# A change to a kernel

A Trainium2 kernel in raw Bass. Each change is traced through the code before it is run; then its result is given, and at the end why.

## The inputs

From the reference program:

~~~python
D_MODEL = 1024
BATCH = 1
SEQ = 256
DEPTH = 1
MEM_LEN = 256
ROPE_THETA = 500000.0
EPS = 1e-6
NEG = -1e30
Q_BLOCK = 128
N_BRANCH = 3
BRANCH_WIDTH = 512
A_HEADS = 8
A_HEAD_DIM = 64
A_ROT = A_HEAD_DIM // 4
IDX_HEADS = 8
IDX_DIM = 64
IDX_ROT = IDX_DIM // 4
TOPK_MAX = 256
B_HEADS = 8
B_NOPE = 64
B_ROPE = 32
B_VDIM = 64
B_QK = B_NOPE + B_ROPE
B_Q_RANK = 384
B_KV_RANK = 256
M_HEADS = 4
M_HEAD_DIM = 128
SPLITS = (
    A_HEADS * A_HEAD_DIM,
    A_HEADS * A_HEAD_DIM,
    A_HEADS * A_HEAD_DIM,
    IDX_HEADS * IDX_DIM,
    IDX_DIM,
    IDX_HEADS,
    BRANCH_WIDTH,
    B_Q_RANK,
    B_KV_RANK,
    B_ROPE,
    BRANCH_WIDTH,
    M_HEADS * M_HEAD_DIM,
    BRANCH_WIDTH,
    N_BRANCH * D_MODEL,
)
D_IN = (4 * A_HEADS * A_HEAD_DIM + IDX_DIM + IDX_HEADS + BRANCH_WIDTH
        + B_Q_RANK + B_KV_RANK + B_ROPE + BRANCH_WIDTH
        + M_HEADS * M_HEAD_DIM + BRANCH_WIDTH + N_BRANCH * D_MODEL)
CHUNK = 64
DA_HEADS = 4
DA_QK_DIM = D_MODEL // 16
def setup_inputs(seed=0):
    out = dict(first_inputs(seed))
    for name, value in second_inputs(seed + 1).items():
        if name != "x":
            out[name + "_2"] = value
    return out
def setup_inputs(seed=0):
    import zlib
    import numpy as np
    out = dict(_drawn_inputs(seed))
    spreads = {}
    factors = {'g_qn_a': 4.446,
     'g_kn_a': 7.616,
     'g_cq': 5.809,
     'g_ckv': 5.054,
     'g_qn_b': 5.232,
     'g_kn_b': 5.168,
     'g_mem': 8.0,
     'g_qn_m': 6.777,
     'g_kn_m': 7.871,
     'da_out_norm_2': 2.77,
     'norm_cross_2': 8.0,
     'norm_mem_2': 4.029,
     'cross_q_norm_2': 8.0,
     'cross_k_norm_2': 5.317,
     'b_group_2': 28.64,
     'b_expert_2': 29.377,
     'gla_out_norm_2': 4.15,
     'norm_ffn_2': 8.0}
    for name, (base, spread) in spreads.items():
        noise = np.random.default_rng([zlib.crc32(name.encode()), seed]).standard_normal(out[name].shape)
        drawn = base * np.exp(spread * noise) if base else spread * noise
        out[name] = __import__('jax').numpy.asarray(drawn.astype(out[name].dtype))
    for name, factor in factors.items():
        out[name] = (out[name] * factor).astype(out[name].dtype)
    return out
~~~

## The kernel

This version passes the check below. Parts that the changes do not touch are left out, as marked.

~~~python
import math
from contextlib import ExitStack
import numpy as np
import concourse.bass as bass
from concourse import mybir
F32 = mybir.dt.float32
I32 = mybir.dt.int32
BF16 = mybir.dt.bfloat16
U32 = mybir.dt.uint32
ALU = mybir.AluOpType
ACT = mybir.ActivationFunctionType
AX_X = mybir.AxisListType.X
P = 128
D = 1024
S = 256
TT = S // P
KD = D // P
# ... lines 18 to 29 left out
GROUPS = N_EXPERTS // GROUP
# ... lines 31 to 33 left out
RING = 4
STREAM = 10
IN_QA, IN_KI, IN_ZA, IN_CQ, IN_CKV, IN_ZB, IN_QM, IN_ZM, IN_GATES = 0, 2048, 2120, 2632, 3016, 3304, 3816, 4328, 4840
PJ_QA, PJ_KA, PJ_VA, PJ_QI, PJ_KI, PJ_WI, PJ_CKV, PJ_KR, PJ_CQ, PJ_QM, PJ_W = 0, 512, 1024, 1536, 2048, 2112, 2120, 2376, 2408, 2792, 3304
GC_NORM, GC_MEM, GC_MIX, GC_CROSS, GC_MEM2, GC_CQ, GC_CKV, GC_GATEB, GC_FFN, GC_N = 0, 8, 16, 24, 32, 40, 43, 45, 47, 55
GB_A, GB_B, GB_M, GB_DA, GB_DAO, GB_GLAO, GB_X, GB_ROUTE, GB_LAM, GB_N = 0, 128, 320, 576, 704, 832, 960, 1472, 1508, 1764
def two_block_layer(nc, A, out):
    ctx = ExitStack()
    with ctx:
        def sb(name, cols, dt=F32, parts=P):
            return ctx.enter_context(nc.sbuf_tensor(name, [parts, cols], dt))
        def sem(name):
            return ctx.enter_context(nc.semaphore(name))
# ... lines 47 to 56 left out
        XT = BIG2[:, 3328:5376]
        R1 = sb("R1", TT * D)
        R2 = sb("R2", KD * S)
        R4 = sb("R4", 1536)
        R5 = sb("R5", 4096)
# ... lines 62 to 66 left out
        before = sb("before", P, BF16)
# ... lines 68 to 84 left out
        SM, EX = SME[:, 0:1024], SME[:, 1024:2048]
# ... lines 86 to 90 left out
        RS = sb("RS", 32)
        SMALL = sb("SMALL", 80)
# ... lines 93 to 100 left out
        XT3, R2T = kt(XT[:, :], KD), kt(R2[:, :], KD)
        PJ3 = PJ[:, 0:TT * PJ_W].rearrange("p (t n) -> p t n", t=TT)
        QB = R4[:, :].rearrange("p (t n) -> p t n", t=TT)
        KB = R2[:, 0:1536].rearrange("p (t h d) -> p t h d", t=TT, h=8)
# ... lines 105 to 120 left out
        LZ, LA, LG_, LSUM = (T[:, i * 512:(i + 1) * 512] for T in (SM, EX) for i in range(2))
# ... lines 122 to 127 left out
        TH = [R3[:, h * 1024:(h + 1) * 1024] for h in range(2)]
# ... lines 129 to 143 left out
        R_den, R_full = rt(492, TT), rt(494, 1)
        R_gate, R_over = rt(496, TT, 32), rt(560, TT, 32)
        SELH = rt(624, TT, 16).bitcast(BF16)
        R_rs = SMALL[:, 76:78]
        M_xt = kt(R1[:, 0:1024], KD)
# ... lines 149 to 154 stand in the diff
        AUX = [ctx.enter_context(nc.psum_tensor(f"AUX{i}", [P, 512], F32)) for i in range(4)]
        SB0, TB, OB = 0, 2, 3
        slot_landed = [sem(f"slot_landed{i}") for i in range(RING)]
        gains_landed = sem("gains_landed")
        small_landed = sem("small_landed")
# ... lines 160 to 181 left out
        kb_joined = sem("kb_joined")
        pads_cleared = sem("pads_cleared")
        relu_used = sem("relu_used")
        masked = sem("masked")
        exped = sem("exped")
# ... lines 187 to 192 stand in the diff
        decay_e = sem("decay_e")
        gla_products = sem("gla_products")
        gla_padded = sem("gla_padded")
        mix_ready = sem("mix_ready")
        router_scaled = sem("router_scaled")
# ... lines 198 to 242 left out
        chunks = [
# ... lines 244 to 280 left out
        for h in range(2):
            chunks.append((f"wcq{h}", 512, [(0, cols(A["w_cq_2"][0], h * 512, h * 512 + 512))]))
        for h in range(2):
            chunks.append((f"wco{h}", 512, [(0, cols(A["w_co_2"][0], h * 512, h * 512 + 512))]))
        chunk_at = {name: c for c, (name, _, _) in enumerate(chunks)}
        landed_value, seen = [], [0] * RING
        for c, (_, _, parts) in enumerate(chunks):
            seen[c % RING] += 16 * len(parts)
            landed_value.append(seen[c % RING])
        def slot_of(name):
            c = chunk_at[name]
            width = chunks[c][1]
            k = SLOT // width
            return slots[c % RING][:, 0:k * width].rearrange("p (k n) -> p k n", k=k)
        acc_no, aux_no, aux_uses, last_job = {}, {}, [0] * 4, {}
        def wait_full(eng, key):
            if key in acc_no:
                n = acc_no[key]
                eng.wait_ge(acc_full[n % 2], n // 2 + 1)
                return ACC[n % 2]
# ... lines 301 to 306 stand in the diff
                eng.wait_ge(acc_free[n % 2], n // 2 + 1)
            else:
                b, n = aux_no[key]
                eng.wait_ge(aux_free[b], n + 1)
        def free_sem(key):
            return acc_free[acc_no[key] % 2] if key in acc_no else aux_free[aux_no[key][0]]
        units = {
            "A": [(t, h) for h in range(4) for t in range(TT)],
            "B": [(t, h) for h in range(4) for t in range(TT)],
            "M": [(None, h) for h in range(4)],
# ... lines 317 to 319 left out
        scales = {"A": 64 ** -0.5, "B": 96 ** -0.5, "M": 128 ** -0.5, "DA": 64 ** -0.5, "C": 256 ** -0.5}
        first_unit, n_units = {}, 0
        for name in ("A", "B", "M", "DA", "C"):
            first_unit[name] = n_units
            n_units += len(units[name])
        def keys_of(t):
            return P if t == 0 else S
# ... lines 327 to 376 left out
        def _(pe):
            def acc(key):
                n = len(acc_no)
                acc_no[key] = n
                if n >= 2:
                    pe.wait_ge(acc_free[n % 2], n // 2)
                return ACC[n % 2], acc_full[n % 2]
# ... lines 384 to 390 left out
            def wait_chunk(name):
                c = chunk_at[name]
                pe.wait_ge(slot_landed[c % RING], landed_value[c])
# ... lines 394 to 415 left out
            def project_t(name, rhs, tiles=4, m=P, after=None, k=KD, a=0, key=None):
                wait_chunk(name)
                bank, full = acc(key or name)
                w = slot_of(name)
                for j in range(tiles):
                    for i in range(k):
                        mm = nc.tensor.matmul(bank[0:m, j * S:(j + 1) * S], w[:, i, a + j * P:a + j * P + m],
                                              rhs[:, i, :], start=(i == 0), stop=(i == k - 1))
                        if (j, i) == (tiles - 1, k - 1):
                            mm.then_inc(full, 1)
                        if after:
                            after(j * k + i + 1, tiles * k)
                last_job[name] = key or name
# ... lines 429 to 462 left out
            def attend(name, a=0, b=None):
                score, value, dims = branches[name]
                U = len(units[name])
                for s in range(a, U + 3 if b is None else b):
# ... lines 467 to 487 left out
                    if s >= 3:
                        u = first_unit[name] + s - 3
                        t, h = units[name][s - 3]
                        nk = keys_of(t)
                        wait_drained(pe, ("T", u))
                        bank, full = aux(OB, ("O", u))
                        p = buf(PT, u)
                        for d in range(dims):
                            for j in range(nk // P):
                                first, last = j == 0, j == nk // P - 1
                                if name == "DA":
                                    mm = nc.tensor.matmul(bank[:, 0:P], p[:, j * P:(j + 1) * P], value(j, h, d),
                                                          start=first, stop=last)
                                elif name in ("A", "B"):
                                    for i in range(2):
                                        mm = nc.tensor.matmul(bank[64 * i:64 * i + 64, i * P:(i + 1) * P],
                                                              value(j, h, d)[:, 64 * i:64 * i + 64],
                                                              p[:, j * 256 + i * P:j * 256 + (i + 1) * P],
                                                              start=first, stop=last)
                                else:
# ... lines 508 to 513 stand in the diff
                    if done == begin + 1:
                        for key in ready:
                            wait_drained(pe, key)
                    upto = a + (b - a) * max(done - begin, 0) // (total - begin)
                    while at[0] < upto:
                        attend(name, at[0], at[0] + 1)
                        at[0] += 1
                return after
# ... lines 522 to 529 left out
            branches = {
                "A": (padded_score, lambda j, h, d: PJ3[:, j, PJ_VA + P * h:PJ_VA + P * h + P], 1),
                "B": (plain_score(lambda t, h, i: QBT[0:96, 2 * h + i, t * P:(t + 1) * P],
# ... lines 533 to 584 left out
            project("ka", XT3)
            project("va", XT3)
            project_t("za", XT3)
# ... lines 588 to 592 left out
            project_t("zb", XT3, after=spread("A", 0, 11, begin=7, ready=tiles + ["va"]))
            project("qm", XT3)
            pe.wait_ge(roped, 2)
            for t in range(TT):
                for g in range(2):
                    turn(g, ("qb", t, g))
# ... lines 599 to 625 stand in the diff
            pe.wait_ge(mem2_landed, 16)
            for t in range(TT):
                for g in range(2):
                    turn(2 * t + g, ("mem2", t, g))
            def merged_half(i):
# ... lines 631 to 636 left out
            project("ckv0", R2T, after=lambda done, total: turn_rows("x1", 1) if done == total - 3 else None)
            wait_turned("x1")
            project_t("gr", XT3, tiles=1, m=16)
            project_t("gqk", XT3)
            wait_drained(pe, "gr")
            bank, full = acc("gate_z")
            for h in range(2):
                mm = nc.tensor.matmul(bank[:, h * S:(h + 1) * S], GW[:, h * P:(h + 1) * P], GRT[:, :],
# ... lines 645 to 737 left out
            def start_sum(t, last):
                wait_drained(pe, last)
# ... lines 740 to 800 left out
            for head in range(4):
                if head < 3:
                    attend("C", 4 + head, 5 + head)
                wait_drained(pe, ("O", first_unit["C"] + head))
# ... lines 805 to 837 left out
            def expert_rows(bank, g, kind, done):
# ... lines 839 to 845 left out
                mm.then_inc(done, 1)
            for g in range(GROUPS):
# ... lines 848 to 877 left out
                for h in range(2):
                    pe.wait_ge(moe_out[h], g + 1)
                    for t in range(TT):
                        last = g == GROUPS - 1
# ... lines 882 to 887 left out
            with pe.If(fullest > CAP):
# ... lines 889 to 897 left out
                with pe.Fori(0, N_EXPERTS) as e:
                    for s in range(3):
                        pe.wait_ge(all_landed[s], e * 16 + 16)
                    for t in range(TT):
# ... lines 902 to 913 left out
                        for k in range(4):
                            for h in range(2):
                                mm = nc.tensor.matmul(ACC[t][:, h * 512:(h + 1) * 512], M_hidt[:, k, :],
# ... lines 917 to 920 left out
        def _(sp):
            sp.dma_start(R1v, rows(A["mem"])).then_inc(mem_landed, 16)
            for dst, src in gains:
                sp.dma_start(dst, src).then_inc(gains_landed, 16)
            sp.dma_start(pos_i[:, :], A["positions"][0].rearrange("(t p) -> p t", p=P),
# ... lines 926 to 932 stand in the diff
                    if c == 0:
                        sp.dma_start(dst[:, 0:4, :], src[:, 0:4, :]).then_inc(first_landed, 16)
                        dst, src = dst[:, 4:KD, :], src[:, 4:KD, :]
                    sp.dma_start(dst, src).then_inc(slot_landed[c % RING], 16)
                if c == 0:
                    sp.dma_start(X3, rows(A["x"])).then_inc(x_landed, 16)
                if c == RING - 1:
# ... lines 940 to 946 stand in the diff
            for name, a, b in (("w_group_2", 32, 36), ("w_expert_2", 0, 32)):
                sp.dma_start(kt(WR, KD)[:, :, a:b], A[name][0].rearrange("(k p) n -> p k n", p=P)).then_inc(router_landed, 16)
            for g in range(GROUPS):
                for kind, w in enumerate((WG, WU, WD)):
                    for e in range(GROUP):
                        n = load_no(g, kind, e)
                        if n in (2, 3):
                            wait_full(sp, last_job[f"wcq{n - 2}"])
                        elif n == 4:
                            wait_full(sp, ("S", first_unit["C"] + 3))
                            wait_full(sp, ("T", first_unit["C"] + 3))
                        elif n in (6, 7):
                            sp.wait_ge(x3_done, n - 4)
                        elif n == 9:
                            wait_full(sp, ("x3", 1, 1))
                            sp.wait_ge(rows_scaled, 2)
                        elif n >= STREAM:
                            before_g, before_kind = (n - STREAM) // GROUP // 3, (n - STREAM) // GROUP % 3
                            sp.wait_ge((moe_gate, moe_up, moe_down[1])[before_kind], before_g + 1)
                        if (g, kind) != (GROUPS - 1, 2):
                            sp.dma_start(stream[n % STREAM], w[g * GROUP + e].rearrange("(p k) n -> p (k n)", p=P)).then_inc(
# ... lines 968 to 974 left out
            sp.wait_ge(flag_ready, 1)
            fullest = sp.value_load(FLAG[0:1, 0:1])
            with sp.If(fullest > CAP):
                sp.wait_ge(moe_down[1], GROUPS)
                for w, dst, landed in ((WG, all_gates[0], 0), (WU, all_gates[1], 1), (WD, all_down, 2)):
                    sp.dma_start(dst, w[0].rearrange("(p k) n -> p k n", p=P)).then_inc(all_landed[landed], 16)
                with sp.Fori(1, N_EXPERTS) as e:
                    srcs = [w[bass.ds(e, 1), :, :].rearrange("e (p k) n -> p (e k) n", p=P) for w in (WG, WU, WD)]
                    sp.wait_ge(all_gate, e * 2)
                    sp.dma_start(all_gates[0], srcs[0]).then_inc(all_landed[0], 16)
                    sp.dma_start(all_gates[1], srcs[1]).then_inc(all_landed[1], 16)
                    sp.wait_ge(all_added, e * 2)
                    sp.dma_start(all_down, srcs[2]).then_inc(all_landed[2], 16)
            for h in range(2):
                for t in range(TT):
                    sp.wait_ge(out_ready[t], h + 1)
                    sp.dma_start(out[0, t * P:(t + 1) * P, h * 512:(h + 1) * 512],
                                 OUT[:, t, h * 512:(h + 1) * 512]).then_inc(stored, 16)
            sp.wait_ge(stored, 32 * TT)
        @block.gpsimd
        def _(pool):
            steps = [0]
            def link(ins):
                steps[0] += 1
                ins.then_inc(pool_steps, 1)
                pool.wait_ge(pool_steps, steps[0])
# ... lines 1001 to 1044 left out
            for t in range(TT):
                for i in range(2):
                    last = g.tensor_copy(EX[:, t * P + 64 * i:t * P + 64 * i + 64], PJ3[:, t, PJ_KI:PJ_KI + 64])
            last.then_inc(roped, 1)
            wait_drained(pool, "ukv0")
            wait_drained(pool, "ukv1")
            for t in range(TT):
                g.tensor_copy(KB[:, t, :, 0:64], KNB[:, t, :, :])
                last = g.tensor_copy(KB[:, t, :, 64:96],
                                     PJ3[:, t, PJ_KR:PJ_KR + 32].unsqueeze(1).broadcast_to([P, 8, 32]))
            last.then_inc(kb_joined, 1)
            pool.wait_ge(heads_normed, 3)
            for t in range(TT):
                rope(heads(QB, t, 0, 8, 96), t, 64, 16, 1, 8)
                rope(KB[:, t, :, :], t, 64, 16, 1, 8)
            g.memset(SMALL[:, 72:73], 0.0).then_inc(roped, 1)
            pool.wait_ge(heads_normed, 4)
# ... lines 1062 to 1067 stand in the diff
            g.memset(ATT, 0.0)
            link(g.memset(causal[:, 128:256], 0.0))
            g.memset(causal[0:64, 192:256], NEG).then_inc(pads_cleared, 1)
            wait_full(pool, ("x1", 1, 1))
            wait_full(pool, ("x1", 1, 0))
            g.memset(ZT[:, :], 0.0).then_inc(pads_cleared, 1)
# ... lines 1074 to 1087 left out
        def _(act):
            a_ = nc.scalar
            steps = [0]
            def link(ins):
                steps[0] += 1
                ins.then_inc(act_steps, 1)
                act.wait_ge(act_steps, steps[0])
            def square_rows(n, src, junk, ready, tiles=range(TT)):
                for r in ready:
                    wait_drained(act, r) if r in acc_no else act.wait_ge(*r)
                for t in tiles:
                    last = a_.activation(junk[:, t, :], src[:, t, :], ACT.Square, scale=D ** -0.5,
                                         accum_out=SMALL[:, 64 + t:65 + t])
                last.then_inc(rows_squared, 1)
            sq_calls = [0]
            def square_heads(src, dst, w):
# ... lines 1104 to 1106 left out
                a_.activation(dst, src, ACT.Square, scale=w ** -0.5).then_inc(squares_ready, 1)
            def drain(key, pairs):
                bank = wait_full(act, key)
                for dst, src in pairs:
                    last = a_.activation(dst, src(bank), ACT.Copy)
                last.then_inc(free_sem(key), 1)
            def by_token(T3, c, width=512):
                return [(T3[:, t, c:c + width], lambda b, t=t: b[:, t * 512:t * 512 + width]) for t in range(TT)]
            def drain_turned(key, dst, n, rows_=P):
                t = key[1]
                drain(key, [(dst[0:rows_, :, t * P:(t + 1) * P],
                             lambda b: b[0:rows_, 0:n * P].rearrange("p (k q) -> p k q", k=n))])
            def drain_padded(key, dst):
# ... lines 1120 to 1123 left out
            def soften(name, a=0, b=None):
                U = len(units[name])
                for s in range(a, U + 2 if b is None else b):
                    if s < U:
# ... lines 1128 to 1131 left out
                        for i in range(2):
                            last = a_.activation(e[:, i, :], e[:, i, :], ACT.Exp, bias=stat(u, 0)[:, i:i + 1],
                                                 accum_out=stat(u, 1)[:, i:i + 1])
                        last.then_inc(exped, 1)
                    if s >= 2:
# ... lines 1137 to 1140 left out
                        if u >= 2:
                            wait_full(act, ("O", u - 2))
                        a_.activation(buf(PT, u)[:, 0:n], bank[:, 0:n], ACT.Copy).then_inc(free_sem(("T", u)), 1)
# ... lines 1144 to 1148 left out
            a_.activation(trig[:, 128:192], trig[:, 64:128], ACT.Sin).then_inc(trig_ready, 1)
            def drain_mem(key, c):
                bank = wait_full(act, key)
                for t in range(TT):
                    last = a_.activation(R1v[:, t, c:c + 512], bank[:, t * 512:(t + 1) * 512], ACT.Copy,
                                         scale=SMALL[:, 74 + t:75 + t])
                last.then_inc(free_sem(key), 1)
# ... lines 1156 to 1164 left out
            for t in range(TT):
                for j, (c, w) in enumerate(((PJ_CQ, 384), (PJ_CKV, 256))):
                    junk = ((SM[:, 0:384], SM[:, 384:640]), (SM[:, 640:1024], EX[:, 768:1024]))[t][j]
                    last = a_.activation(junk, PJ3[:, t, c:c + w], ACT.Square, scale=w ** -0.5,
                                         accum_out=SMALL[:, 68 + 2 * t + j:69 + 2 * t + j])
            last.then_inc(rows_squared, 1)
# ... lines 1171 to 1186 left out
            for n in range(8):
# ... lines 1188 to 1191 left out
                a_.activation(buf(SM, n)[:, 0:2 * nk], bank[:, 0:2 * nk], ACT.Relu).then_inc(free_sem(("dots", n)), 1)
# ... lines 1193 to 1197 left out
            def tanh_of(key, dst, cols_=lambda b: b[:, :], done=None):
                bank = wait_full(act, key)
                a_.activation(dst, cols_(bank), ACT.Tanh, scale=0.5).then_inc(done or tanh_ready, 1)
            tanh_of("za", ZT[:, 0:1024])
# ... lines 1202 to 1205 left out
            tanh_of("zb", ZT[:, 1024:2048])
# ... lines 1207 to 1209 left out
            for t in range(TT):
                for h in range(2):
                    drain_turned(("qb", t, h), QBT[:, 4 * h:4 * h + 4, :], 4, 96)
                    drain_turned(("kb", t, h), KBT[:, 4 * h:4 * h + 4, :], 4, 96)
            soften("B")
            tanh_of("zm", ZT[:, 2048:3072])
            for t in range(TT):
# ... lines 1217 to 1232 stand in the diff
            act.wait_ge(mem2_scaled, 1)
            square_rows(3, X3, ZTv, ["wout0", "wout1"])
            def drain_mem2(key, T3, c):
                bank = wait_full(act, key)
                for t in range(TT):
                    last = a_.activation(T3[:, t, c:c + 512], bank[:, t * 512:(t + 1) * 512], ACT.Copy,
                                         scale=SMALL[:, 78 + t:79 + t])
                last.then_inc(free_sem(key), 1)
            drain_mem2("ckv0", R1v, 0)
            drain("gr", [(GRT[:, :], lambda b: b[0:16, 0:S])])
            bank = wait_full(act, "gqk")
            a_.activation(GQ, bank[:, 0:512], ACT.Copy, scale=64 ** -0.5)
            a_.activation(GK, bank[:, 512:1024], ACT.Copy).then_inc(free_sem("gqk"), 1)
            bank = wait_full(act, "gate_z")
            for h in range(2):
                last = a_.activation(LZ[:, h * S:(h + 1) * S], bank[:, h * S:(h + 1) * S], ACT.Identity,
                                     bias=GC[:, GC_GATEB + h:GC_GATEB + h + 1])
            last.then_inc(free_sem("gate_z"), 1)
# ... lines 1251 to 1253 left out
            a_.activation(LA, LA, ACT.Ln, bias=1.0).then_inc(decay_a, 1)
# ... lines 1255 to 1262 left out
            a_.activation(EL, LSUM, ACT.Exp).then_inc(decay_e, 1)
# ... lines 1264 to 1271 left out
            a_.activation(SMALL[:, 50:52], SMALL[:, 48:50], ACT.Exp).then_inc(lambda_exp, 1)
# ... lines 1273 to 1285 left out
            for k in range(2):
                wait_drained(act, ("O", first_unit["C"] - 1 - k))
            square_heads(MIXA, SQ[:, 0:1024].rearrange("p (t n) -> p t n", t=TT), 128)
            for h in (1, 0):
                for t in range(TT):
                    drain_turned(("mix", t, h), XT3[:, 4 * h:4 * h + 4, :], 4)
# ... lines 1292 to 1311 left out
            def square_x3(t, h):
                act.wait_ge(rows_out, 2 * t + h + 1)
                a_.activation(ZTv[:, t, h * 512:(h + 1) * 512], X3[:, t, h * 512:(h + 1) * 512], ACT.Square,
                              scale=D ** -0.5, accum_out=SMALL[:, 64 + 2 * t + h:65 + 2 * t + h]).then_inc(x3_squared, 1)
            def scale_rows(t):
                act.wait_ge(x3_scale, t + 1)
                a_.activation(ZTv[:, t, :].rearrange("q (k p) -> q k p", k=KD), X3[:, t, :].rearrange("q (p k) -> q k p", k=KD),
                              ACT.Copy, scale=R_rs[:, t:t + 1]).then_inc(rows_scaled, 1)
# ... lines 1320 to 1330 left out
            a_.activation(R_exp, R_dif, ACT.Exp).then_inc(route_exp, 1)
            for g in range(GROUPS):
                act.wait_ge(moe_gate, g + 1)
                a_.activation(M_gated, AUX[2][:, :], ACT.Tanh, scale=0.5).then_inc(moe_tanh, 1)
                act.wait_ge(moe_picks_turned, g + 1)
                a_.activation(M_place, AUX[3][:, 0:256], ACT.Copy).then_inc(moe_picks_t, 1)
# ... lines 1337 to 1339 left out
                for h in range(2 if g < GROUPS - 1 else 1):
                    act.wait_ge(moe_down[h], g + 1)
                    a_.activation(M_o[:, h * 512:(h + 1) * 512], AUX[2 + h][:, :], ACT.Copy).then_inc(moe_out[h], 1)
            with act.If(fullest > CAP):
                with act.Fori(0, N_EXPERTS * TT) as u:
                    act.wait_ge(all_gate, u + 1)
                    a_.activation(M_gated, AUX[0][:, :], ACT.Tanh, scale=0.5).then_inc(all_tanh, 1)
# ... lines 1347 to 1352 left out
        def _(dve):
            v = nc.vector
            steps = [0]
            def link(ins):
                steps[0] += 1
                ins.then_inc(dve_steps, 1)
                dve.wait_ge(dve_steps, steps[0])
            def rsqrt(n, src, out=None):
# ... lines 1361 to 1368 left out
                for k in range(3):
# ... lines 1370 to 1374 left out
                    dst = y if k < 2 else RS[:, 0:n] if out is None else out
# ... lines 1376 to 1431 left out
                ins.then_inc(free_sem(("S", u)), 1)
                wait_drained(dve, ("S", u))
                v.tensor_reduce(stat(u, 0), m, AX_X, ALU.max, negate=True).then_inc(masked, 1)
            def normalize(name, u, t, h):
# ... lines 1436 to 1439 left out
                if name == "DA":
                    link(v.tensor_scalar(e[:, 0, :], e[:, 0, :], stat(u, 2)[:, 0:1], None, ALU.mult))
                    link(v.tensor_scalar(stat(u, 2)[:, 1:2], stat(u, 2)[:, 1:2], SMALL[:, 54:55], None, ALU.mult))
                    v.scalar_tensor_tensor(out=e[:, 0, :], in0=e[:, 1, :], scalar=stat(u, 2)[:, 1:2], in1=e[:, 0, :],
                                           op0=ALU.mult, op1=ALU.add).then_inc(normed, 1)
                else:
                    v.tensor_tensor(e, e, stat(u, 2).unsqueeze(2).broadcast_to([P, 2, nk]), ALU.mult).then_inc(normed, 1)
            def take_output(name, u, t, h):
                bank = wait_full(dve, ("O", u))
                free = free_sem(("O", u))
# ... lines 1450 to 1460 left out
                ins.then_inc(free, 1)
            def attention(name, a=0, b=None):
                U = len(units[name])
                for s in range(a, U + 3 if b is None else b):
                    for lag, step in ((0, mask_scores), (1, normalize), (3, take_output)):
                        if 0 <= s - lag < U:
                            step(name, first_unit[name] + s - lag, *units[name][s - lag])
            tanhs = [0]
            def silu_t(key, dst):
# ... lines 1470 to 1472 left out
                v.scalar_tensor_tensor(out=dst, in0=dst, scalar=1.0, in1=bank[:, :], op0=ALU.add,
                                       op1=ALU.mult).then_inc(free_sem(key), 1)
            dve.wait_ge(consts_ready, 1)
            bank = wait_full(dve, "gains")
            v.tensor_copy(GC[:, :], bank[:, 0:GC_N]).then_inc(free_sem("gains"), 1)
# ... lines 1478 to 1500 left out
            drain_rows("x0", XT3, GC_NORM)
# ... lines 1502 to 1517 left out
            for t in range(TT):
                for name, n, dst, gain in (("cq", 3, CQT, GC_CQ), ("ckv", 2, CKVT, GC_CKV)):
                    bank = wait_full(dve, (name, t))
                    v.tensor_tensor(dst[:, :, t * P:(t + 1) * P], bank[:, 0:n * P].rearrange("p (k q) -> p k q", k=n),
                                    GC[:, gain:gain + n].unsqueeze(2).broadcast_to([P, n, P]),
                                    ALU.mult).then_inc(free_sem((name, t)), 1)
# ... lines 1524 to 1589 left out
            norm_heads(SQ[:, :], 32, 64, apply_a(lambda t: hv(PJ3[:, t, 0:1024], 16), None, GB_A), 2)
            silu_t("za", ZT[:, 0:1024])
            attention("A")
            silu_t("zb", ZT[:, 1024:2048])
            norm_heads(SQ[:, 0:1024], 8, 128,
# ... lines 1595 to 1607 stand in the diff
                    ins.then_inc(free_sem(key), 1)
                    if n:
                        wait_drained(dve, key)
                        ins = v.tensor_tensor(dst, dst, tmp, ALU.add)
                        if n == 2:
# ... lines 1613 to 1616 left out
            def add_to_x(key, h, factor):
                bank = wait_full(dve, key)
                x = X3[:, :, h * 512:(h + 1) * 512]
                v.scalar_tensor_tensor(out=x, in0=bank[:, :].rearrange("p (t n) -> p t n", t=TT), scalar=factor, in1=x,
                                       op0=ALU.mult, op1=ALU.add).then_inc(free_sem(key), 1)
# ... lines 1622 to 1628 left out
            drain_rows("x1", XT3, GC_MIX)
            lam = GB[:, GB_LAM:GB_LAM + 256].rearrange("p (a b d) -> p a b d", a=2, b=2)
            link(v.tensor_tensor(lam[:, :, 0, :], lam[:, :, 0, :], lam[:, :, 1, :], ALU.mult))
            v.tensor_reduce(SMALL[:, 48:50], lam[:, :, 0, :], AX_X, ALU.add).then_inc(lambda_dots, 1)
# ... lines 1633 to 1642 left out
            v.tensor_tensor(chunked_(LE), ls[:, :, 63:64].broadcast_to([P, 8, CHUNK]), ls, ALU.subtract).then_inc(decay_a, 1)
# ... lines 1644 to 1653 left out
            for t in range(TT):
# ... lines 1655 to 1657 left out
                v.copy_predicated(ATT[:, t, :, :], future[:, :].bitcast(U32).unsqueeze(1).broadcast_to([P, 4, P]),
                                  pb[:, 1]).then_inc(free_sem(("intra", t)), 1)
# ... lines 1660 to 1662 left out
            v.tensor_copy(KEN[64:128, 1, :, :], kb_[64:128]).then_inc(free_sem("kend"), 1)
            dve.wait_ge(tanh_ready, 4)
            bank = wait_full(dve, "gg")
            v.scalar_tensor_tensor(out=GG, in0=GG, scalar=1.0, in1=bank[:, :].rearrange("p (t n) -> p t n", t=TT),
                                   op0=ALU.add, op1=ALU.mult).then_inc(free_sem("gg"), 1)
            for c in range(3):
# ... lines 1669 to 1678 left out
                ins.then_inc(free_sem(("state", c)), 1)
# ... lines 1680 to 1708 left out
            def add_tile(key, t):
                bank = wait_full(dve, (key, t))
                v.tensor_tensor(X3[:, t, :], bank[:, :], X3[:, t, :], ALU.add).then_inc(free_sem((key, t)), 1)
                wait_drained(dve, (key, t))
            for t in range(TT):
                add_tile("wo", t)
                norm_tile(t, X3, ZTv, 6 + t)
                drain_rows("x2", XT3, GC_CROSS, [t])
# ... lines 1717 to 1721 left out
            def take_x3(t, h):
                dve.wait_ge(x3_done, 1 + t + (t and h))
                v.tensor_copy(X3[:, t, h * 512:(h + 1) * 512], ACC[t][:, h * 512:(h + 1) * 512]).then_inc(rows_out, 1)
            def scale_of(t):
# ... lines 1726 to 1728 left out
                v.tensor_tensor(SMALL[:, c:c + 1], SMALL[:, c:c + 1], SMALL[:, c + 1:c + 2], ALU.add).then_inc(x3_summed, 1)
# ... lines 1730 to 1732 left out
            def route(t):
                bank = wait_full(dve, ("router", t))
                v.scalar_tensor_tensor(out=R_log[:, t, 0:36], in0=bank[:, 0:36], scalar=R_rs[:, t:t + 1],
                                       in1=GB[:, GB_ROUTE:GB_ROUTE + 36], op0=ALU.mult,
                                       op1=ALU.add).then_inc(free_sem(("router", t)), 1)
# ... lines 1738 to 1747 left out
            def rank(t):
                dve.wait_ge(route_ready, t + 1)
                bank = wait_full(dve, ("ranks", t))
                v.scalar_tensor_tensor(out=R_rank[:, t, :], in0=bank[:, 0:32], scalar=1.0, in1=SELH[:, t, :], op0=ALU.add,
                                       op1=ALU.mult).then_inc(free_sem(("ranks", t)), 1)
# ... lines 1753 to 1867 left out
~~~

## The check

Each version is built for the chip and then run in the instruction-level simulator with its race detector on. The run must end, and the outputs must be finite and agree with the reference within bounds. A version can fail by a data race, a semaphore race, a deadlock, NaN or inf, wrong values, a read of memory that it has not written, or a refusal by the build. The simulator fills memory that was never written with NaN and refuses most reads of bytes that still belong to an earlier tile. The race detector takes semaphore waits and drains, with what follows from them, as order. Queue order serves between TensorE's matmuls and transposes, except in the row-tile case below; on another engine it does not order a compute instruction's write after an earlier compute instruction's read, whatever the distance. It also counts as data races, when nothing orders them, two engines on one PSUM bank and 32-partition quadrant, reads included; two matmuls from different row tiles of one tiling mode into one bank and quadrant; and two Pool instructions in which different Q7 cores both read or both write the same 16 partitions, the cores being counted from each operand's start partition. A wait on an engine's compute instruction covers its earlier compute instructions. Most reads of SBUF or PSUM bytes last written under another tensor's name are refused, padding included.

## Change 1, to the kernel above

~~~diff
--- before.py
+++ after.py
@@ -149,6 +149,9 @@
         M_o, M_gated, M_hid = R2[:, 0:1024], R2[:, 1024:1536], R2[:, 1536:2048]
         M_hidt, M_place = kt(R3[:, 0:512], 4), R3[:, 512:768]
         M_pick, M_gpick = (R3[:, 768 + i * 256:1024 + i * 256].rearrange("p (t n) -> p t n", t=TT) for i in range(2))
+        gate_chunks = [f"gate{n}{h}" for n in range(3) for h in range(2)]
+        T_x = R2[:, :].rearrange("p (i k q) -> p i k q", i=4, k=4)
+        S_a, S_b = (R5[:, 2048 + 1024 * i:3072 + 1024 * i].rearrange("p (k n) -> p k n", k=4) for i in range(2))
         spare = [R5[:, :], SQE[:, :], BIG2[:, 1280:5376], BIG1[:, 2048:6144]]
         OUT = v2(R1)
         ACC = [ctx.enter_context(nc.psum_tensor(f"ACC{i}", [P, 1024], F32)) for i in range(2)]
@@ -187,6 +190,11 @@
         normed = sem("normed")
         tanh_ready = sem("tanh_ready")
         merged_ready = sem("merged_ready")
+        x_sums = sem("x_sums")
+        w_sums = sem("w_sums")
+        block_products = sem("block_products")
+        gate_sums = sem("gate_sums")
+        gate_tanh = sem("gate_tanh")
         lambda_dots = sem("lambda_dots")
         lambda_exp = sem("lambda_exp")
         decay_a = sem("decay_a")
@@ -301,6 +309,11 @@
             b, n = aux_no[key]
             eng.wait_ge(aux_full[b], n + 1)
             return AUX[b]
+        def wait_chunk_used(eng, job):
+            if isinstance(job, int):
+                eng.wait_ge(block_products, 4 * job + 4)
+            else:
+                wait_full(eng, job)
         def wait_drained(eng, key):
             if key in acc_no:
                 n = acc_no[key]
@@ -508,6 +521,36 @@
                                     mm = nc.tensor.matmul(bank[:, d * 256:(d + 1) * 256], value(j, h, d),
                                                           p[:, j * 256:(j + 1) * 256], start=first, stop=last)
                         mm.then_inc(full, 1)
+            def x_block(i, j):
+                return XT3[:, 4 * i:4 * i + 4, j * P:(j + 1) * P]
+            def project_blocks(name, after=None):
+                c = gate_chunks.index(name)
+                wait_chunk(name)
+                w = slot_of(name)
+                def w_block(i, j):
+                    return w[:, 4 * j:4 * j + 4, 256 * i:256 * i + 256]
+                if c == 0:
+                    pe.wait_ge(x_sums, 4)
+                low, low_full = acc((name, "low"))
+                products = [(w_block(0, 0), x_block(0, 0), None, False), (w_block(0, 1), x_block(1, 0), None, True),
+                            (S_a, T_x[:, 0], 1, False), (S_b, T_x[:, 1], 3, True),
+                            (w_block(1, 0), T_x[:, 2], 3, False), (w_block(1, 1), T_x[:, 3], None, True),
+                            (S_b, x_block(1, 1), 4, True)]
+                for m, (left, right, sums, last) in enumerate(products):
+                    if m == 4:
+                        high, high_full = acc((name, "high"))
+                    bank = (low if m < 4 else high)[:, 256 * (m % 4):256 * (m % 4) + 256]
+                    if sums:
+                        pe.wait_ge(w_sums, 4 * c + sums)
+                    for j in range(2):
+                        for k in range(4):
+                            mm = nc.tensor.matmul(bank[:, j * P:(j + 1) * P], left[:, k, j * P:(j + 1) * P], right[:, k, :],
+                                                  start=(k == 0), stop=(k == 3))
+                            if last and (j, k) == (1, 3):
+                                mm.then_inc(block_products, 1)
+                            if after:
+                                after(m * 8 + j * 4 + k + 1)
+                last_job[name] = c
             def spread(name, a, b, begin=0, ready=()):
                 at = [a]
                 def after(done, total):
@@ -599,27 +642,30 @@
                     turn(2 + g, ("kb", t, g))
             tiles = [(name, t, g) for t in range(TT) for g in range(2) for name in ("qb", "kb")]
             project_t("zm", XT3, after=spread("B", 0, 11, begin=5, ready=tiles))
-            def start_m(done, total):
+            def start_m(done):
                 if done == 2:
                     pe.wait_ge(heads_normed, 5)
                     for t in range(TT):
                         turn(t, ("qm", t))
                         turn(2 + t, ("km", t))
-                if done == 12:
+                if done == 14:
                     for t in range(TT):
                         wait_drained(pe, ("qm", t))
                         wait_drained(pe, ("km", t))
                     wait_drained(pe, "mv")
-                m_part(done, total)
-            m_part = spread("M", 0, 4, begin=12)
-            project_t("gate00", XT3, after=start_m)
-            project_t("gate01", XT3, after=spread("M", 4, 7))
+                if done in (14, 22, 30, 38):
+                    attend("M", (done - 14) // 8, (done - 14) // 8 + 1)
+            def end_m(done):
+                if done in (6, 18, 30):
+                    attend("M", 4 + (done - 6) // 12, 5 + (done - 6) // 12)
+            project_blocks("gate00", start_m)
+            project_blocks("gate01", end_m)
             wait_drained(pe, ("O", first_unit["A"] + 7))
             for h in range(2):
                 project_t("wb0", YT[:, 0:4, :], k=4, a=512 * h, key=f"wb0{h}")
             for n in (1, 2):
-                project_t(f"gate{n}0", XT3)
-                project_t(f"gate{n}1", XT3)
+                project_blocks(f"gate{n}0")
+                project_blocks(f"gate{n}1")
                 wait_drained(pe, ("O", first_unit["ABM"[n]] + len(units["ABM"[n]]) - 1))
                 for h in range(2):
                     project_t(f"wb{n}", YT[:, 4 * n:4 * n + 4, :], k=4, a=512 * h, key=f"wb{n}{h}")
@@ -926,7 +972,7 @@
                          allow_slow_non_contiguous=True).then_inc(pos_landed, 16)
             for c, (name, width, parts) in enumerate(chunks):
                 if c >= RING:
-                    wait_full(sp, last_job[chunks[c - RING][0]])
+                    wait_chunk_used(sp, last_job[chunks[c - RING][0]])
                 for first, src in parts:
                     k, n = src.shape[1], src.shape[2]
                     dst = slot_of(name)[:, 0:k, first:first + n]
@@ -940,7 +986,7 @@
                     for dst, src in small:
                         sp.dma_start(dst, src).then_inc(small_landed, 16)
                 if name == "wout0":
-                    wait_full(sp, "gate21")
+                    wait_chunk_used(sp, last_job["gate21"])
                     sp.dma_start(v2(XT), rows(A["mem_2"])).then_inc(mem2_landed, 16)
             wait_full(sp, ("mix", 1, 1))
             wait_full(sp, ("mix", 1, 0))
@@ -1062,6 +1108,33 @@
             for t in range(TT):
                 rope(heads(PJ3, t, PJ_QA, 16, 64), t, 0, 8, 2, 16)
             g.memset(SMALL[:, 73:74], 0.0).then_inc(roped, 1)
+            def add(out, a, b, op, counter, value):
+                g.tensor_tensor(out, a, b, op).then_inc(counter, 1)
+                pool.wait_ge(counter, value)
+            for t in range(TT):
+                for h in range(2):
+                    wait_full(pool, ("kb", t, h))
+            xb = [[XT3[:, 4 * i:4 * i + 4, j * P:(j + 1) * P] for j in range(2)] for i in range(2)]
+            add(T_x[:, 0], xb[0][1], xb[0][0], ALU.subtract, x_sums, 1)
+            add(T_x[:, 1], xb[1][1], T_x[:, 0], ALU.subtract, x_sums, 2)
+            add(T_x[:, 2], xb[1][1], xb[0][1], ALU.subtract, x_sums, 3)
+            add(T_x[:, 3], T_x[:, 1], xb[1][0], ALU.subtract, x_sums, 4)
+            for k in range(2):
+                wait_full(pool, ("S", first_unit["B"] + len(units["B"]) - 1 - k))
+            for c, name in enumerate(gate_chunks):
+                pool.wait_ge(slot_landed[chunk_at[name] % RING], landed_value[chunk_at[name]])
+                w = slot_of(name)
+                w11, w12, w21, w22 = (w[:, 4 * j:4 * j + 4, 256 * i:256 * i + 256] for i in range(2) for j in range(2))
+                if c:
+                    pool.wait_ge(block_products, 4 * c - 2)
+                add(S_a, w21, w22, ALU.add, w_sums, 4 * c + 1)
+                add(w21, w11, w21, ALU.subtract, w_sums, 4 * c + 2)
+                if c:
+                    pool.wait_ge(block_products, 4 * c)
+                add(S_b, S_a, w11, ALU.subtract, w_sums, 4 * c + 3)
+                pool.wait_ge(block_products, 4 * c + 2)
+                add(S_b, w12, S_b, ALU.subtract, w_sums, 4 * c + 4)
+            pool.wait_ge(block_products, 4 * len(gate_chunks))
             for k in range(2):
                 wait_full(pool, ("O", first_unit["M"] + 2 + k))
             g.memset(QPAD, 0.0).then_inc(pads_cleared, 1)
@@ -1217,16 +1290,14 @@
                 drain_turned(("qm", t), QMT, 4)
                 drain_turned(("km", t), KMT, 4)
             by_half = lambda b: b[:, :].rearrange("p (t n) -> p t n", t=TT)
-            whole = lambda b: b[:, :]
+            def tanh_gate(c):
+                act.wait_ge(gate_sums, 7 * c + 7)
+                a_.activation(TH[c % 2], TH[c % 2], ACT.Tanh, scale=0.5).then_inc(gate_tanh, 1)
             soften("M", 0, 4)
-            tanh_of("gate00", TH[0], whole, free_sem("gate00"))
+            tanh_gate(0)
             soften("M", 4)
-            wait_drained(act, ("O", first_unit["M"] - 1))
-            tanh_of("gate01", TH[1], whole, free_sem("gate01"))
-            for n in (1, 2):
-                for h in range(2):
-                    wait_drained(act, f"wb{n - 1}{h}")
-                    tanh_of(f"gate{n}{h}", TH[h], whole, free_sem(f"gate{n}{h}"))
+            for c in range(1, 6):
+                tanh_gate(c)
             wait_drained(act, "wb21")
             act.wait_ge(rows_squared, 3)
             square_rows(2, v2(XT), R3v, [(mem2_landed, 16)])
@@ -1595,13 +1666,43 @@
                        lambda: apply_heads(lambda t: (hv(PJ3[:, t, PJ_QM:PJ_QM + 512], 4), 4 * t), GB_M), 1)
             attention("B")
             silu_t("zm", ZT[:, 2048:3072])
-            attention("M")
+            def gate_blocks(c):
+                low, high = (ACC[acc_no[gate_chunks[c], part] % 2] for part in ("low", "high"))
+                m1, m2, m5, m6 = (low[:, 256 * i:256 * i + 256].rearrange("p (j q) -> p j q", j=2) for i in range(4))
+                m7, m4, m3 = (high[:, 256 * i:256 * i + 256].rearrange("p (j q) -> p j q", j=2) for i in range(3))
+                out = TH[c % 2].rearrange("p (i j t q) -> p i j t q", i=2, j=2, t=TT)
+                o11, o12, o21, o22 = (out[:, i, :, t, :] for i in range(2) for t in range(TT))
+                done = [7 * c]
+                def add(dst, a, b, op=ALU.add, free=None):
+                    done[0] += 1
+                    ins = v.tensor_tensor(dst, a, b, op).then_inc(gate_sums, 1)
+                    if free:
+                        ins.then_inc(free_sem(free), 1)
+                    dve.wait_ge(gate_sums, done[0])
+                dve.wait_ge(block_products, 4 * c + 1)
+                add(o11, m1, m2)
+                dve.wait_ge(block_products, 4 * c + 2)
+                add(o21, m6, m1)
+                add(o12, m5, o21)
+                dve.wait_ge(block_products, 4 * c + 3)
+                add(o22, m7, o21)
+                add(o21, o22, m4, ALU.subtract)
+                add(o22, m5, o22, free=(gate_chunks[c], "low"))
+                dve.wait_ge(block_products, 4 * c + 4)
+                add(o12, m3, o12, free=(gate_chunks[c], "high"))
+            attention("M", 0, 4)
+            gate_blocks(0)
+            attention("M", 4)
+            gate_blocks(1)
             for n in range(3):
+                for h in range(2):
+                    if n:
+                        gate_blocks(2 * n + h)
                 for h in range(2):
                     dst = R1[:, h * 1024:(h + 1) * 1024]
                     tmp = R4[:, 0:1024]
                     key = f"wb{n}{h}"
-                    wait_drained(dve, f"gate{n}{h}")
+                    dve.wait_ge(gate_tanh, 2 * n + h + 1)
                     bank = wait_full(dve, key)
                     ins = v.scalar_tensor_tensor(out=dst if n == 0 else tmp, in0=TH[h], scalar=1.0, in1=bank[:, :],
                                                  op0=ALU.add, op1=ALU.mult)
~~~

### Trace

1. The diff in order.
 - Views: `T_x` (R2, 4 blocks of 512 columns), `S_a` and `S_b` (R5 columns 2048 to 4095).
 - Five new semaphores: `x_sums`, `w_sums`, `block_products`, `gate_sums`, `gate_tanh`.
 - `wait_chunk_used`: an integer job waits on `block_products`.
 - PE: `project_blocks` computes seven block products per gate chunk in two ACC tensors, keyed `(name,"low")` and `(name,"high")`. The M attention is spread by hand, and the gate `project_t` calls are replaced.
 - SP: two waits go through `wait_chunk_used`.
 - Pool: `T_x` sums, then `S_a`, `S_b` and an in-place `w21` per chunk.
 - ACT: `tanh_gate` in place on `TH`.
 - DVE: `gate_blocks` combines ACC into `TH`; `wait_drained(dve, gate..)` becomes a wait on `gate_tanh`.

2. Is the algebra right? Write A for the weight blocks and B for the x blocks. Pool makes S1 = w21+w22 and S3 = w11-w21 (in place), then S2 = S1-w11 and S4 = w12-S2. It also makes T1 = B12-B11, T2 = B22-T1, T3 = B22-B12 and T4 = T2-B21. The products are A11·B11, A12·B21, S1·T1, S2·T2, S3·T3, A22·T4 and S4·B22. DVE forms U2 = m6+m1, o12 = m5+U2+m3, U3 = m7+U2, o21 = U3-m4 and o22 = U3+m5. This is the Winograd form and each output block is correct.

3. Are the Pool sums ordered against PE? For c = 0, `S_a` gives `w_sums` 1, `w21` 2, `S_b` 3. Product 2 waits for 1, product 3 for 3, product 4 (the altered `w21`) for 3, and product 6 for 4. The second `S_b` write waits for `block_products >= 2`, which product 3 gives. For c = 1 the `S_a` write waits for 2 and `S_b` for 4. For c = 5 these are 18 and 20, and `w_sums` ends at 24. No write overtakes a reader. Before the first write to R5, Pool waits for the last B scores. The earlier owners of R2 and R5 stand partly in lines left out.

4. Do PE and DVE meet in one PSUM bank? An ACC tensor is 1024 fp32, two 2 KiB banks. Products 0 and 1 fill the first bank of low and raise `block_products` to 4c+1; DVE then reads only m1 and m2 while PE writes the second bank. `m6`, `m5` are read after 4c+2, `m7`, `m4` after 4c+3, and `m3` after 4c+4. The groups inside a bank run one after another, each with its own start, on disjoint columns, so a later start does no harm to a finished group.

5. Are the DVE operands legal? `add(o11, m1, m2)` and `add(o21, m6, m1)` each take two tensor inputs from PSUM. The Trainium skill's PSUM page says a VectorE instruction may take at most one tensor input from PSUM, and that with two the second reads as zeros without an error. On the chip o11 would be M1 alone, and U2 would be M6 alone, spoiling the other three blocks. This is a fault of values, if the run gets to the comparison; whether a build check stops it is not stated.

6. Is the M attention still paired? PE runs `attend("M")` for s = 0 to 3 at counts 14, 22, 30, 38 and s = 4 to 6 at 6, 18, 30. ACT softens steps 0 to 3, then tanh 0, then 4 to 5; DVE takes 0 to 3, `gate_blocks(0)`, then 4 to 6. PE finishes gate00 without needing a later DVE step, and gate01's low waits for the drain that `gate_blocks(0)` makes. This part proceeds.

7. Do the ACC counters still agree? `acc` numbers every use n, waits for `acc_free[n % 2] >= n // 2`, and returns `acc_full[n % 2]`. `wait_full` waits for `acc_full[n % 2] >= n // 2 + 1`, so each earlier use of that ACC must have raised `acc_full` once. The replaced `project_t` did so with `mm.then_inc(full, 1)`.

8. `project_blocks` calls `acc` twice, binding `low_full` and `high_full`. Its only increment is `mm.then_inc(block_products, 1)`; neither name is used again. The free side is kept, since `free=(gate_chunks[c], "low")` and `"high"` each raise `acc_free`. So gate00 and gate01 use four numbers, two on each ACC, and each `acc_full` falls two behind.

9. Numbers: let gate00 low be n = 2q (the parity does not matter). The numbers are then 2q, 2q+1, 2q+2, 2q+3, with `wb00` at 2q+4 and `wb01` at 2q+5. Before them `acc_full[0]` is q. `wb00` raises it to q+1. DVE runs `wait_full(dve, "wb00")`, which needs q+3.

10. Could a later use supply the missing two? `wb01` raises the other ACC to q+1. The next use of ACC 0 is gate10 low, number 2q+6, which raises no `acc_full`, and its `acc` waits for `acc_free[0] >= q+3`. The frees so far on ACC 0 are q+2; the third comes from DVE draining `wb00`, the instruction behind the wait. PE therefore stops at `project_blocks("gate10")` and DVE at `wb00`, each needing the other. No printed engine raises `acc_full` besides PE's producers.

11. Does DVE get as far as that wait? `gate_blocks(0)` and `gate_blocks(1)` wait on `block_products` only, reaching 4 and 8, and `tanh_gate(0)` and `(1)` raise `gate_tanh` on `gate_sums` 7 and 14. The wait for `gate_tanh >= 1` passes, then `wb00` blocks. Pool's later wait for products 9 and up also never passes.

12. Weighing. The missing `acc_full` increments stop DVE and PE on every schedule at `wb00`, before any output can be compared, so the two-PSUM-input fault of step 5 would show only in a run that ended. A refusal at build for those operands is the lesser possibility, as the skill describes them as running without an error. The forecast is a hang.

Verdict before the run: it deadlocks (chance of passing: 3 in 100).

### Result

The version was refused by the build.

~~~text
AssertionError: tensor_tensor: in0 and in1 cannot both be in PSUM; an instruction reads at most one non-scalar input from PSUM (copy one to SBUF first)
  line 1423, in two_block_layer: @block.vector
  line 1694, in _: gate_blocks(0)
  line 1683, in gate_blocks: add(o11, m1, m2)
  line 1678, in add: ins = v.tensor_tensor(dst, a, b, op).then_inc(gate_sums, 1)
~~~

## Trying a fix

Step 5 found it: `add(o11, m1, m2)` at line 1683 has both inputs in PSUM, as does `add(o21, m6, m1)`. One SBUF copy of `m1` in `o21` serves both. Steps 7 to 10 name the second fault: `acc_full` needs one rise per ACC use.

~~~diff
--- before.py
+++ after.py
@@ -549,4 +549,6 @@
                             if last and (j, k) == (1, 3):
                                 mm.then_inc(block_products, 1)
+                            elif m in (2, 4) and (j, k) == (1, 3):
+                                mm.then_inc(low_full if m == 2 else high_full, 1)
                             if after:
                                 after(m * 8 + j * 4 + k + 1)
@@ -1292,5 +1294,5 @@
             by_half = lambda b: b[:, :].rearrange("p (t n) -> p t n", t=TT)
             def tanh_gate(c):
-                act.wait_ge(gate_sums, 7 * c + 7)
+                wait_drained(act, (gate_chunks[c], "high"))
                 a_.activation(TH[c % 2], TH[c % 2], ACT.Tanh, scale=0.5).then_inc(gate_tanh, 1)
             soften("M", 0, 4)
@@ -1673,15 +1675,19 @@
                 out = TH[c % 2].rearrange("p (i j t q) -> p i j t q", i=2, j=2, t=TT)
                 o11, o12, o21, o22 = (out[:, i, :, t, :] for i in range(2) for t in range(TT))
-                done = [7 * c]
+                done = [5 * c]
                 def add(dst, a, b, op=ALU.add, free=None):
-                    done[0] += 1
-                    ins = v.tensor_tensor(dst, a, b, op).then_inc(gate_sums, 1)
+                    ins = v.tensor_tensor(dst, a, b, op)
                     if free:
                         ins.then_inc(free_sem(free), 1)
-                    dve.wait_ge(gate_sums, done[0])
+                        wait_drained(dve, free)
+                    else:
+                        done[0] += 1
+                        ins.then_inc(gate_sums, 1)
+                        dve.wait_ge(gate_sums, done[0])
                 dve.wait_ge(block_products, 4 * c + 1)
-                add(o11, m1, m2)
+                link(v.tensor_copy(o21, m1))
+                add(o11, o21, m2)
                 dve.wait_ge(block_products, 4 * c + 2)
-                add(o21, m6, m1)
+                add(o21, m6, o21)
                 add(o12, m5, o21)
                 dve.wait_ge(block_products, 4 * c + 3)
~~~

Each DVE sum now reads at most one PSUM tensor, and each ACC use raises `acc_full` once, so `wb00` reaches its count. The two freeing sums raise only `acc_free`, so no instruction carries two increments; five sums per chunk remain on `gate_sums`, and `tanh_gate` waits for the drained high part. Both ACC parts are still freed after their last read. The main risk is an earlier owner of R2, R3 or R5 in left-out lines. Chance of passing: 77 in 100.

The patched version passed the check.

The run confirms that the patched version builds, ends and gives right values; it was not run on a chip. The patch cures both faults. The hunks were not tested alone, so no run shows by itself that the added `acc_full` increments or the single increments were needed; the need for the former rests on the count in steps 7 to 10. It gives up the meaning of those increments: they come at products 2 and 4, before either part is complete, so `wait_full` on these keys would pass early. No printed line makes such a wait.

## Why change 1 failed

The deciding rule, which the Trainium skill's page on PSUM states too, allows a VectorE instruction at most one tensor input from PSUM. Before the change, ScalarE's tanh carried each gate from `ACC` into `TH`, which is SBUF, so VectorE's product paired `TH` with a single PSUM tensor.

For the second fault the rule is that a counting wait computed from use numbers needs one increment for each number handed out by `acc`.

The trace in hindsight. Step 5 reached the right operands and cited the right rule. It then treated the matter as a fault of values and left open whether the build looks at it. Step 12 said that this fault would show only in a run that ended, which is false, and ranked that refusal as "the lesser possibility" behind the hang. A build refusal comes before any wait can block, and the check's text lists "a refusal by the build". An operand rule plainly broken in a static call should have been ranked first.

Step 11 is wrong that `gate_blocks` waits on `block_products` only: `add` also waits on `gate_sums`, but VectorE's own sums raise it, so those waits pass. Steps 7 to 10 count correctly: `wb00` asks for q+3 where its own increment brings `acc_full[0]` only to q+1. That hang was not run; the patched version removes it by raising `low_full` and `high_full` once per chunk.

No step looked at the two `then_inc` calls that `add` puts on one instruction when `free` is given. The patched version has one; whether two would be refused was not run.

To carry over. When a change makes VectorE combine matmul results directly, list the memory of both tensor inputs of each call; two in PSUM break a static operand rule, which can stop the build before any hang or wrong value found elsewhere.
